# A change to a kernel

A Trainium2 kernel in raw Bass. Each change is traced through the code before it is run; then its result is given, and at the end why.

## The inputs

From the reference program:

~~~python
D_MODEL = 1024
BATCH = 1
SEQ = 256
DEPTH = 2
EPS = 1e-6
ROPE_THETA = 10000.0
NEG_INF = -1e30
D_FF = 2816
N_BRANCH = 3
MIX_WIDTH = 512
MLA_HEADS = 8
MLA_Q_RANK = 256
MLA_KV_RANK = 128
MLA_NOPE = 64
MLA_ROPE = 32
MLA_V = 64
MLA_QK = MLA_NOPE + MLA_ROPE
ATTN_BLOCK_Q = 128
GDN_HEADS = 4
GDN_DK = 128
GDN_DV = 128
GDN_CONV = 4
GDN_CHUNK = 64
MOBA_HEADS = 8
MOBA_DH = 64
MOBA_BLOCK = 256
MOBA_TOPK = 3
MOBA_QCHUNK = 64
IN_SPLITS = (
    MLA_Q_RANK,
    MLA_KV_RANK,
    MLA_ROPE,
    GDN_HEADS * GDN_DK,
    GDN_HEADS * GDN_DK,
    GDN_HEADS * GDN_DV,
    GDN_HEADS,
    GDN_HEADS,
    GDN_HEADS * GDN_DV,
    3 * MOBA_HEADS * MOBA_DH,
    N_BRANCH * D_MODEL,
)
D_IN = sum(IN_SPLITS)
SC_GROUPS = 8
SC_WIDTH = 512
SC_WIDTH_CONV = 3
CF_GROUPS = 8
CF_WIDTH = 512
CF_WIDTH_CONV = 31
EV_IN = 3 * SC_WIDTH + 2 * CF_WIDTH
EV_OUT_IN = SC_WIDTH + CF_WIDTH
LRU_HEADS = 8
LRU_WIDTH = 512
LRU_BLOCK = LRU_WIDTH // LRU_HEADS
LRU_CONV = 4
LRU_C = 8.0
def setup_inputs(seed=0):
    out = dict(first_inputs(seed))
    for name, value in second_inputs(seed + 1).items():
        if name != "x":
            out[name + "_2"] = value
    return out
def setup_inputs(seed=0):
    import zlib
    import numpy as np
    out = dict(_drawn_inputs(seed))
    spreads = {}
    factors = {'ffa_norm': 2.938,
     'mla_cq_norm': 8.0,
     'mla_ckv_norm': 8.0,
     'mla_q_norm': 8.0,
     'mla_k_norm': 8.0,
     'gdn_out_norm': 4.845,
     'moba_q_norm': 8.0,
     'moba_k_norm': 8.0,
     'ffb_norm': 3.761,
     'ev_cf_conv_b_2': 20.542,
     'ev_cf_ln_g_2': 21.388,
     'ev_cf_ln_b_2': 64.0,
     'od_lru_conv_b_2': 200.0,
     'od_lru_ba_2': 200.0,
     'od_lru_bx_2': 200.0,
     'od_q_norm_g_2': 143.672,
     'od_k_norm_g_2': 154.743,
     'ffn_conv_b_2': 64.0,
     'mix_norm_g_2': 2.86,
     'ffn_norm_g_2': 8.0,
     'od_lru_wa_2': 47.504,
     'od_lru_wx_2': 29.104,
     'od_lru_lam_2': 48.304,
     'od_lru_conv_w_2': 8.0}
    for name, (base, spread) in spreads.items():
        noise = np.random.default_rng([zlib.crc32(name.encode()), seed]).standard_normal(out[name].shape)
        drawn = base * np.exp(spread * noise) if base else spread * noise
        out[name] = jnp.asarray(drawn.astype(out[name].dtype))
    for name, factor in factors.items():
        out[name] = (out[name] * factor).astype(out[name].dtype)
    return out
~~~

## The kernel

This version passes the check below. Parts that the changes do not touch are left out, as marked.

~~~python
from contextlib import ExitStack
import numpy as np
import concourse.bass as bass
from concourse import mybir
F32 = mybir.dt.float32
F32R = mybir.dt.float32r
ACT = mybir.ActivationFunctionType
ALU = mybir.AluOpType
AX = mybir.AxisListType
PART = 128
TOK = 256
TT = TOK // PART
DM = 1024
KC = DM // PART
FF = 2816
FT = FF // PART
DEPTH = 2
EPS = 1e-6
NEG = -1e30
UC = 1024
RAW = 3
SLOTS = 6
AHEAD = SLOTS - 1
WARM = 16
MH, MD = 8, 64
LH, LN, LR, LV = 8, 64, 32, 64
LD = LN + LR
QR, KVR = 256, 128
GH, GD, GK = 4, 128, 4
CFK, SCK = 31, 3
TAP_STEP = 4
TAP_ROWS = PART // TAP_STEP
TAP_GROUPS = -(-CFK // TAP_STEP)
UPAD = TOK + TAP_STEP * TAP_GROUPS
USPAN = UPAD - TAP_STEP
DG, DH, DD = 3, 4, 64
DW = DG * DH * DD
# ... lines 38 to 43 stand in the diff
SUM_NORMS = tuple(sorted(FFN_NORMS + MIX_NORMS))
FFN_UNITS = (("ffa", 0), ("ffb", 0), ("ffa", 1), ("ffb", 1), ("ffn", 0), ("ffn", 1))
RAW_MIXES = (0,)
def plan():
    at, n = {}, 0
    def run(name, count):
        nonlocal n
        at[name] = n
        n += count
    for l in range(DEPTH):
        run(("ffa", l), 3 * FT)
        run(("small", l), 4)
        run(("gdn", l), 12)
        run(("z", l), 4)
        run(("moba", l), 12)
        run(("gates_a", l), 8)
        run(("gates_b", l), 8)
        run(("up", l), 3)
        run(("gates_c", l), 8)
        run(("branch", l), 12)
        run(("out", l), 8)
        run(("ffb", l), 3 * FT)
    run("ev_in", 20)
    run("ev_out", 8)
    run(("ffn", 0), 3 * FT)
    run("lru_in", 8)
    run("dil_in", 18)
# ... lines 71 to 76 left out
def order():
    seq, pos = [], {}
    def take(name, units):
        pos[name] = len(seq)
        seq.extend(units)
# ... lines 82 to 129 left out
CONST, N_CONST = columns(
    [("ident", 128), ("tri", 128), ("id64", 64), ("m0", 64), ("m0t", 64), ("mt", (LEVELS - 2) * 64), ("causal", 128),
     ("cosm", TT * 32), ("sinm", TT * 32), ("cosl", TT * 16), ("sinl", TT * 16), ("rows", TAP_ROWS)])
LATE, N_LATE = columns([("dneg", 9 * 128), ("wa", 512), ("wx", 512)])
def constants():
    out, late = np.zeros((PART, N_CONST), np.float32), np.zeros((PART, N_LATE), np.float32)
# ... lines 136 to 141 left out
    put("rows", (i % TAP_ROWS == np.arange(TAP_ROWS)[None, :]).astype(np.float32))
# ... lines 143 to 171 left out
class Events:
    def __init__(self, sem, steps):
        self.sem, self.steps, self.done = sem, {s: n for n, s in enumerate(steps)}, 0
# ... lines 175 to 196 left out
def build(nc, stream, params, consts, late_in, x_in, out):
    with ExitStack() as ctx:
        def sb(name, shape, dt=F32):
            return ctx.enter_context(nc.sbuf_tensor(name, shape, dt))
        def sem(name):
            return ctx.enter_context(nc.semaphore(name))
        raw = sb("raw", [PART, RAW, UC])
        w_hi = sb("w_hi", [PART, SLOTS, UC], F32R)
        w_lo = sb("w_lo", [PART, SLOTS, UC], F32R)
        x = sb("x", [PART, KC, TOK])
        tmp = sb("tmp", [PART, KC, TOK])
        a_both = sb("a_both", [PART, 20, 2, TOK], F32R)
        a_hi, a_lo = a_both[:, :, 0, :], a_both[:, :, 1, :]
        par = sb("par", [PART, N_HALVED + N_WHOLE])
        con = sb("con", [PART, N_CONST])
        ones = sb("ones", [PART, PART])
        nhalf = sb("nhalf", [PART, 64])
        sc = sb("sc", [PART, 512])
        diag = sb("diag", [PART, TOK])
        gates = sb("gates", [PART, 24, TOK])
        arena = sb("arena", [PART, 13184])
        ps = ctx.enter_context(nc.psum_tensor("ps", [PART, 8, 512], F32))
        raw_loaded = [sem(f"raw_loaded{i}") for i in range(RAW)]
        params_loaded, gain_loaded, stored = sem("params_loaded"), sem("gain_loaded"), sem("stored")
        x_loaded = [sem(f"x_loaded{i}") for i in range(KC // 2)]
        bank_done = sem("bank_done")
        consts_set, halved = sem("consts_set"), sem("halved")
        hi_ready, split_ready, unit_used = sem("hi_ready"), sem("split_ready"), sem("unit_used")
        consts_loaded = sem("consts_loaded")
        sq_sum, rrow_ready, gs_ready = sem("sq_sum"), sem("rrow_ready"), sem("gs_ready")
        lo_copied, gu_added = sem("lo_copied"), sem("gu_added")
        xg_hi, xg_ready = sem("xg_hi"), sem("xg_ready")
        x_ready, sq_ready, stat_ready, var_ready = sem("x_ready"), sem("sq_ready"), sem("stat_ready"), sem("var_ready")
        rs_ready, diag_ready, bc_ready = sem("rs_ready"), sem("diag_ready"), sem("bc_ready")
        hn_ready, h_hi_ready, h_ready = sem("hn_ready"), sem("h_hi_ready"), sem("h_ready")
        gate_act, gu_ready, gu_hi_ready, gu_split = sem("gate_act"), sem("gu_ready"), sem("gu_hi_ready"), sem("gu_split")
        conv_in, conv_used = sem("conv_in"), sem("conv_used")
        dve_chain, act_chain, pool_chain = sem("dve_chain"), sem("act_chain"), sem("pool_chain")
        loop_chain = sem("loop_chain")
        cb_ready, conv_ready, silu_th = sem("cb_ready"), sem("conv_ready"), sem("silu_th")
        z_th, zs_ready, m_ready, gate_evac = sem("z_th"), sem("zs_ready"), sem("m_ready"), sem("gate_evac")
        scores_ready, nmax_ready, exp_done, p_ready = sem("scores_ready"), sem("nmax_ready"), sem("exp_done"), sem("p_ready")
        pt_ps, pt_ready, o_ready, o_hi, o_split = sem("pt_ps"), sem("pt_ready"), sem("o_ready"), sem("o_hi"), sem("o_split")
        merge_read, mix_ready, mix_hi, mix_split = sem("merge_read"), sem("mix_ready"), sem("mix_hi"), sem("mix_split")
        pe_ev = [Events(sem("pe_step"), PE_STEPS)]
        dve_ev = [Events(sem("dve_step"), DVE_STEPS)]
        act_ev = [Events(sem("act_step"), ACT_STEPS)]
        pool_ev = [Events(sem("pool_step"), POOL_STEPS)]
        PE, DV, AC, PO = pe_ev[0], dve_ev[0], act_ev[0], pool_ev[0]
        PE2, DV2 = Events(sem("pe_step2"), PE2_STEPS), Events(sem("dve_step2"), DVE2_STEPS)
# ... lines 247 to 253 stand in the diff
        d_scores, d_nmax, d_exp, d_p = sem("d_scores"), sem("d_nmax"), sem("d_exp"), sem("d_p")
        d_ptps, d_pt, d_o, d_hi, d_lo = sem("d_ptps"), sem("d_pt"), sem("d_o"), sem("d_hi"), sem("d_lo")
        def before(t):
            return t - sum(n < t for n in FFN_NORMS)
        def wide_tiles(F):
            return (FT - 3) * (F // FT) + F % FT - 1
        def gate_at(l, i):
            return POS["gates", l] + i if i < EARLY_GATES else POS["late_gates", l] + i - EARLY_GATES
        def fill_at(l, fill):
            kind, i = fill
            return gate_at(l, i) if kind == "g" else POS["branch_gdn", l] + i
        def pair_stats(p):
            return [sc[:, 448 + 16 * p + 4 * i:452 + 16 * p + 4 * i] for i in range(4)]
        def half(name, i=0, n=1):
            lo, _ = HALVED[name]
            return par[:, lo + i:lo + i + n]
        def whole(name, i=0, n=1):
            lo, _ = WHOLE[name]
            return par[:, N_HALVED + lo + i:N_HALVED + lo + i + n]
        def const(name, i=0, n=None):
            lo, hi = CONST[name]
            return con[:, lo + i:(hi if n is None else lo + i + n)]
        ident = const("ident")
        def bank(b, lo=0, hi=512):
            return ps[:, b, lo:hi]
        def flat(ap):
            return ap.rearrange("p a b -> p (a b)")
        def over(ap, n):
            return ap.unsqueeze(2).broadcast_to([PART, ap.shape[1], n])
        def each(ap, n):
            return ap.unsqueeze(1).broadcast_to([PART, n, ap.shape[1]])
# ... lines 285 to 325 left out
        cn = tmpf[:, 768:1536].rearrange("p (a b) -> p a b", b=QR + KVR)
        sA, sB = reg(6144, 1024), gup[:, 2048:3072]
        qTl = arena[0:LD, 6144:8192].rearrange("p (a b) -> p a b", b=TOK)
        kTl = tmp[0:LD, :, :]
        th2, a2, gu2 = reg(0, 2, TOK), reg(512, 2, TOK), reg(1024, 2, TOK)
        msum, mB = reg(4096, 4, 512), reg(0, 2, 512)
        gh2 = reg(1536, 2, TOK)
        gus = reg(2048, 2, 512)
        rrow = reg(3072, TOK)
        ssum = reg(3328, 2, TOK)
        glo = reg(3840, 2, TOK)
        F2 = 2 * DEPTH * FT
        gflat = gates[:, :, :].rearrange("p a b -> p (a b)")
        late = gflat[:, 0:N_LATE]
        dneg = late[:, 0:9 * 128].rearrange("p (a b) -> p a b", b=3 * 128)
        gr = lambda lo, *d: (gflat[:, lo:lo + int(np.prod(d))] if len(d) == 1 else
                             gflat[:, lo:lo + int(np.prod(d))].rearrange("p (a b) -> p a b", b=d[-1]))
        ub = reg(0, 4, UPAD)
        cf = reg(1152, 4, TOK)
        cx = reg(2176, 4, TOK + SCK - 1)
        csb = reg(3208, 4, TOK)
        ysc = reg(4232, 4, TOK)
        o2 = reg(5256, 8, TOK)
        lnth = reg(7304, 4, TOK)
        ur = reg(8328, 4 * TAP_STEP, USPAN)
        er, er2 = tmp[:, 4, :], tmp[:, 5, :]
        ev_pair = [reg(4232 + 512 * i, 512) for i in range(2)]
# ... lines 353 to 358 stand in the diff
        qkv = reg(3088, TT, 3 * DW)
        Pd = [reg(7696, 3, 384), reg(8848, 3, 384)]
        PTd = [reg(10000, 3, 384), reg(11152, 3, 384)]
        dsq = {"k": reg(10000, TT, DW), "q": reg(10000 + 2 * DW, TT, DW)}
        dil = {"k": qkv[:, :, DW:2 * DW], "q": qkv[:, :, 0:DW]}
        dss = {"k": sc[:, 352:376], "q": sc[:, 376:400]}
        drs = {"k": sc[:, 400:424], "q": sc[:, 424:448]}
        dgain = sc[:, 448:449]
        qTd, kTd = reg(0, 6, TOK), reg(1536, 6, TOK)
        thr, thi, aa = gr(2200, 4, TOK), gr(3224, 4, TOK), gr(4248, 4, TOK)
        tqb, gin = tmp[:, 0:4, :], tmp[:, 4:8, :]
        block = ctx.enter_context(nc.Block())
        @block.sync
        def _(sp):
            g0 = N_HALVED + WHOLE["ffa", 0][0]
            sp.dma_start(par[:, g0:g0 + KC], params[:, g0:g0 + KC]).then_inc(gain_loaded, 16)
            for i in range(2):
                sp.dma_start(x[:, 2 * i:2 * i + 2, :], x_in[:, 2 * i:2 * i + 2, :]).then_inc(x_loaded[i], 16)
            sp.dma_start(raw[:, 1, :], stream[1]).then_inc(raw_loaded[1], 16)
            sp.dma_start(raw[:, 2, :], stream[2]).then_inc(raw_loaded[2], 16)
            def load(u):
                sp.wait_ge(split_ready, u - RAW + 1)
                sp.dma_start(raw[:, u % RAW, :], stream[STREAM[u]]).then_inc(raw_loaded[u % RAW], 16)
            def load_ffn(n0):
                for u in range(max(n0, RAW), n0 + 4):
                    load(u)
                if n0 == 0:
                    sp.dma_start(con[:], consts).then_inc(consts_loaded, 16)
                with sp.Fori(0, FT - 2) as r:
                    for i, shift in enumerate((1, 1, -2)):
                        u = n0 + 4 + i
                        sp.wait_ge(split_ready, 3 * r + u - RAW + 1)
                        sp.dma_start(raw[:, u % RAW, :], stream[bass.ds(3 * r + u + shift, 1)].rearrange("o p n -> (o p) n")
                                     ).then_inc(raw_loaded[u % RAW], 16)
# ... lines 393 to 403 stand in the diff
                load_ffn(n0)
# ... lines 405 to 411 stand in the diff
                sp.dma_start(out[:, c, :], x[:, c, :]).then_inc(stored, 16)
            sp.wait_ge(stored, 16 * KC)
            sp.wait_ge(late_loaded, 16)
        @block.scalar
        def _(act):
            chain = [0]
            def link(ins):
                chain[0] += 1
                ins.then_inc(act_chain, 1)
                act.wait_ge(act_chain, chain[0])
            def split(u, j=0):
                if u >= UNITS:
                    return
                act.wait_ge(raw_loaded[u % RAW], 16 * (u // RAW + 1 + 2 * j))
                if u >= SLOTS:
                    act.wait_ge(unit_used, u - SLOTS + 1 + 6 * j)
                nc.scalar.activation(w_hi[:, u % SLOTS, :], raw[:, u % RAW, :], ACT.Copy).then_inc(hi_ready, 1)
            def norm(t):
                for c in range(KC):
                    act.wait_ge(x_ready, 8 * (t - 1) + c + 1)
                    nc.scalar.activation(tmp[:, c, :], x[:, c, :], ACT.Square).then_inc(sq_ready, 1)
                for c in range(KC):
                    act.wait_ge(hn_ready, 8 * before(t) + c + 1)
                    nc.scalar.activation(a_hi[:, c, :], tmp[:, c, :], ACT.Copy).then_inc(h_hi_ready, 1)
            def mix_norm(l, t):
                for c in range(KC):
                    act.wait_ge(x_ready, 8 * (t - 1) + c + 1)
# ... lines 439 to 542 left out
            def attention(l, kind, chunk, scale, rs=None):
                n0 = 8 * l + 4 * kind
                for j in range(4):
                    for f in FILLS[kind][j][0]:
# ... lines 547 to 552 left out
                    f, = FILLS[kind][j][1]
# ... lines 554 to 559 left out
                f = LAST_FILL[kind]
# ... lines 561 to 563 left out
            def mixer(l):
# ... lines 565 to 614 left out
                def moba_split(*units):
                    for i in units:
# ... lines 617 to 715 left out
                            if n == 2:
                                late_gate(n)
                        exp_scores(8 * l + 4, None, sc[:, 192:208])
                        late_gate(3)
                    act.wait_ge(*PE.at(l, name))
                    v = ps[0:LD, b:b + 2, :].rearrange("p b (h t) -> p (b h) t", t=TOK)
                    if gain is None:
                        nc.scalar.activation(o, v, ACT.Copy).then_inc(*AC.sig(l, name))
                    else:
                        nc.scalar.activation(o, v, ACT.Copy, scale=gain).then_inc(*AC.sig(l, name))
                attention(l, 1, 8, None, sc[:, 192:208])
                for dp in range(4):
                    split(POS["branch_mla", l] + dp + AHEAD)
                    if dp:
                        mix_high(l, dp - 1)
                mix_high(l, 3)
                for k in range(KC):
                    split(POS["out", l] + k + AHEAD)
            def mix_high(l, dp):
                act.wait_ge(mix_ready, 4 * l + dp + 1)
                nc.scalar.activation(a_hi[:, 2 * dp:2 * dp + 2, :], msum[:, dp, :].rearrange("p (a b) -> p a b", b=TOK), ACT.Copy).then_inc(mix_hi, 1)
            def current_tap(F, p, j=0):
                lo = HALVED["fconv", (F - F2) // FT][0] + 4 * ((F - F2) % FT)
                w = par[:, lo + 2:lo + 3] if isinstance(j, int) else par[:, bass.ds(lo + 2 + 8 * j, 1)]
                b = par[:, lo + 3:lo + 4] if isinstance(j, int) else par[:, bass.ds(lo + 3 + 8 * j, 1)]
                act.wait_ge(gs_ready, F + 1 + 2 * j)
                nc.scalar.activation(gh2[:, p, :], gus[:, p, 0:TOK], ACT.Identity, scale=w, bias=b).then_inc(conv_in, 1)
# ... lines 743 to 752 stand in the diff
                        e = nc.scalar.activation(cf[:, i, :], bank(2 + p, (i % 2) * TOK, (i % 2 + 1) * TOK), ACT.Identity,
                                                 scale=0.5, bias=whole("cfbias", i))
                    e.then_inc(*AC2.sig(0, f"cf{p}"))
                for i in range(4):
                    u = n0 + 8 + 2 * i
                    if i < 3:
                        split(u + AHEAD)
                    if i in (1, 2):
                        conv_out(i - 1)
                    split(u + 1 + AHEAD)
                    if i == 2:
                        split(u + 2 + AHEAD)
                        for p in range(2):
                            act.wait_ge(*DV2.at(0, f"cen{p}"))
                            nc.scalar.activation(flat(tmp[:, 2 * p:2 * p + 2, :]), flat(cf[:, 2 * p:2 * p + 2, :]), ACT.Square
                                                 ).then_inc(*AC2.sig(0, f"lnsq{p}"))
                b0, e0 = n0 + 16, POS["ev_out"]
                split(b0 + AHEAD)
                split(b0 + 1 + AHEAD)
                def ysc_high(q):
                    act.wait_ge(b_read, q + 1)
                    nc.scalar.activation(a_hi[:, 8 + 2 * q:10 + 2 * q, :], o2[:, 2 * q:2 * q + 2, :], ACT.Copy).then_inc(*AC2.sig(0, f"ysc_hi{q}"))
                ysc_high(0)
                split(b0 + 2 + AHEAD); split(b0 + 3 + AHEAD)
                ysc_high(1)
                split(e0 + AHEAD); split(e0 + 1 + AHEAD)
                for p in range(2):
# ... lines 780 to 789 left out
            def odd():
# ... lines 791 to 803 left out
                def dil_split(*units):
                    for i in units:
# ... lines 806 to 891 left out
            for l in range(DEPTH):
# ... lines 893 to 898 left out
                if l:
                    lo, hi = HALVED["cfconv"]
                    for j in range(TAP_STEP):
                        act.dma_start(wrep[TAP_ROWS * j:TAP_ROWS * (j + 1), :, :],
                                      params[:, lo:hi].rearrange("(q c) n -> c q n", c=TAP_ROWS)).then_inc(taps_loaded, 16)
                ffn(POS["ffb", l], F); F += FT
            for i, mix in enumerate((even, odd)):
# ... lines 906 to 916 left out
        def _(pool):
# ... lines 918 to 952 left out
            n_taps = 4 * TAP_STEP * TAP_GROUPS
            pool.wait_ge(mix_ready, 4 * DEPTH)
            nc.gpsimd.memset(wcomp, 0.0).then_inc(taps_set, 1)
            pool.wait_ge(taps_loaded, 16 * TAP_STEP)
            pool.wait_ge(taps_set, 1)
            for j in range(TAP_STEP):
                r, m = slice(TAP_ROWS * j, TAP_ROWS * (j + 1)), len(range(j, CFK, TAP_STEP))
                for i in range(4):
                    o = wcomp[r, TAP_STEP * TAP_GROUPS * i:TAP_STEP * TAP_GROUPS * (i + 1)].rearrange("p (q g) -> p q g", g=TAP_GROUPS)
                    nc.gpsimd.tensor_copy(o[:, :, 0:m], wrep[r, :, CFK * i + j:CFK * (i + 1):TAP_STEP]).then_inc(taps_set, 1)
            pool.wait_ge(taps_set, 1 + 4 * TAP_STEP)
            for c in range(4):
                part = slice(n_taps // 4 * c, n_taps // 4 * (c + 1))
                nc.gpsimd.tensor_tensor(wtap[:, part, :], each(const("rows"), n_taps // 4), over(wcomp[:, part], TAP_ROWS), ALU.mult
# ... lines 967 to 977 left out
        def _(dve):
# ... lines 979 to 988 left out
            V.memset(ones[:], 1.0).then_inc(consts_set, 1)
            def split(u, j=0):
                if u >= UNITS:
                    return
                dve.wait_ge(hi_ready, u + 1 + 6 * j)
                V.tensor_tensor(w_lo[:, u % SLOTS, :], raw[:, u % RAW, :], w_hi[:, u % SLOTS, :], ALU.subtract
                                ).then_inc(split_ready, 1)
            def update(t, units, factor, gain=None, mixer=None):
                for c in range(KC):
                    if c < KC - 2:
                        dve.wait_ge(bank_done, 3 * (t - 1) + c // 2 + 1)
                    else:
                        dve.wait_ge(unit_used, units)
                    V.scalar_tensor_tensor(x[:, c, :], bank(c // 2, (c % 2) * TOK, (c % 2 + 1) * TOK), factor, x[:, c, :],
                                           ALU.mult, ALU.add).then_inc(x_ready, 1)
                    if mixer is not None and c >= 2:
                        mixer_low(mixer, t, c - 2)
                if gain:
                    for c in range(KC):
                        gained_low(t, c, gain)
                    square_sums(t)
            def square_sums(t):
                dve.wait_ge(sq_ready, 8 * t + 8)
                link(V.tensor_tensor(tmp[:, 0:4, :], tmp[:, 0:4, :], tmp[:, 4:8, :], ALU.add))
                V.tensor_tensor(ssum, tmp[:, 0:2, :], tmp[:, 2:4, :], ALU.add).then_inc(sq_sum, 1)
            def variance(t, b=6):
# ... lines 1015 to 1024 stand in the diff
                    dve.wait_ge(gain_loaded, 16)
                    dve.wait_ge(x_loaded[c // 2], 16)
                else:
                    dve.wait_ge(x_ready, 8 * (t - 1) + c + 1)
                V.scalar_tensor_tensor(a_lo[:, c, :], x[:, c, :], whole(gain, c), a_hi[:, c, :], ALU.mult, ALU.subtract
                                       ).then_inc(h_ready, 1)
            def norm(t, gain):
                variance(t)
                scales(t)
                def low(c):
                    dve.wait_ge(h_hi_ready, 8 * t + c + 1)
                    V.tensor_tensor(a_lo[:, c, :], tmp[:, c, :], a_hi[:, c, :], ALU.subtract).then_inc(h_ready, 1)
                for c in range(KC):
                    V.scalar_tensor_tensor(tmp[:, c, :], x[:, c, :], whole(gain, c), bank(7, 0, TOK), ALU.mult, ALU.mult
                                           ).then_inc(hn_ready, 1)
                    if c >= 2:
                        low(c - 2)
                low(KC - 2)
                low(KC - 1)
            def scaled_narrow(p, u_end):
                dve.wait_ge(unit_used, u_end)
                V.tensor_tensor(gus[:, p, :].rearrange("p (a b) -> p a b", b=TOK), bank(4 + 2 * p).rearrange("p (a b) -> p a b", b=TOK),
                                each(rrow, 2), ALU.mult).then_inc(gs_ready, 1)
            def added(p, W, j=0):
                dve.wait_ge(lo_copied, W + 2 * j)
                V.tensor_tensor(gus[:, p, :].rearrange("p (a b) -> p a b", b=TOK), ps[:, 4 + 2 * p:6 + 2 * p, 0:TOK], glo, ALU.add
# ... lines 1051 to 1056 left out
            def mix_norm(l, t):
# ... lines 1058 to 1063 left out
                scales(t)
# ... lines 1065 to 1090 left out
            def ffn(n0, F0, t, conv=False):
# ... lines 1092 to 1126 left out
                scales(t)
# ... lines 1128 to 1161 left out
            def score_max(g, scale, rs=None):
# ... lines 1163 to 1165 left out
                link(V.tensor_tensor(v, v, const("causal").unsqueeze(1).unsqueeze(1).broadcast_to([PART, 2, 2, 128]), ALU.add))
# ... lines 1167 to 1200 left out
            def attention(l, kind, chunk, scale, rs=None):
                n0 = 8 * l + 4 * kind
                if kind:
                    score_max(n0, scale, rs)
                for j in range(4):
                    first, (second,) = FILLS[kind][j]
                    if j < 3:
                        normalise(n0 + j)
                    if j or kind:
                        for f in first:
                            split(fill_at(l, f) + AHEAD)
                    if kind == 0 and j == 0:
# ... lines 1213 to 1215 left out
                    if kind == 0 and j == 0:
# ... lines 1217 to 1220 left out
                    if kind == 0 and j == 2:
                        normalise(n0 + 3)
                    if kind == 0 and j in (1, 2):
                        rope_tables(l, j)
                    if kind and j:
# ... lines 1226 to 1228 left out
                    if kind and j == 2:
                        normalise(n0 + 3)
                    if kind:
                        merge(l, 2 * j)
                o_low(n0 + 3, chunk + 3)
                split(fill_at(l, LAST_FILL[kind]) + AHEAD)
                if kind:
# ... lines 1236 to 1239 left out
            def rope_tables(l, j):
                for name in (("mlaq", "mlak")[j - 1],):
                    gain = whole((name, l), LN, LR).rearrange("p (s d) -> p s d", s=2).unsqueeze(1).broadcast_to([PART, TT, 2, 16])
                    for o, tab in zip(tabs[name], ("cosl", "sinl")):
                        n = tick(V.tensor_tensor(o.rearrange("p t (s d) -> p t s d", s=2),
                                                 const(tab).rearrange("p (t d) -> p t d", t=TT).unsqueeze(2).broadcast_to([PART, TT, 2, 16]),
# ... lines 1246 to 1264 left out
            def mixer(l):
# ... lines 1266 to 1281 left out
                beta, sp, g = sc[:, 104:112], sc[:, 232:240], sc[:, 240:248]
                def latents(p):
                    if p < 0:
# ... lines 1285 to 1288 left out
                        log1p(sc[:, 64:72], sp, sc[:, 248:256], sc[:, 256:264], sc[:, 264:272])
                        link(V.scalar_tensor_tensor(sp, sc[:, 32:40], 0.0, sp, ALU.max, ALU.add))
                        ea = sc[:, 56:60]
                        tick(V.scalar_tensor_tensor(g[:, 0:4], sp[:, 0:4], -1.0, ea, ALU.mult, ALU.mult))
                        V.scalar_tensor_tensor(g[:, 4:8], sp[:, 4:8], -1.0, ea, ALU.mult, ALU.mult).then_inc(*DV.sig(l, "g"))
# ... lines 1294 to 1331 left out
                def moba_split(*units):
                    for i in units:
# ... lines 1334 to 1346 left out
                for name in ("mobaq", "mobak"):
                    gain = whole((name, l), 0, MD).rearrange("p (s d) -> p s d", s=2).unsqueeze(1).broadcast_to([PART, TT, 2, 32])
                    for o, tab in zip(mtabs[name], ("cosm", "sinm")):
                        tick(V.tensor_tensor(o.rearrange("p t (s d) -> p t s d", s=2),
                                             const(tab).rearrange("p (t d) -> p t d", t=TT).unsqueeze(2).broadcast_to([PART, TT, 2, 32]),
# ... lines 1352 to 1407 left out
                def moba_step(m):
                    if m == 1:
                        dve.wait_ge(*AC.at(l, "mobasq"))
                        for q, r in enumerate((sA, sB)):
# ... lines 1412 to 1484 left out
                V.tensor_tensor(O, O, over(sc[:, 152:160], 128), ALU.mult).then_inc(*DV.sig(l, "on"))
# ... lines 1486 to 1506 left out
                for o, tab in zip(rP, tabs["mlaq"]):
                    n = tick(V.tensor_tensor(o.rearrange("p (t h d) -> p t h d", t=TT, d=LR), qr, tab.unsqueeze(2).broadcast_to([PART, TT, LH, LR]), ALU.mult))
# ... lines 1509 to 1515 left out
                V.tensor_tensor(kl[:, :, LN:LD].rearrange("p (t h) d -> p t h d", t=TT), kr.unsqueeze(2).broadcast_to([PART, TT, LH, LR]),
                                halves(rk).unsqueeze(3).broadcast_to([PART, TT, LH, LR]), ALU.mult).then_inc(*DV.sig(l, "mlak"))
                link(V.tensor_reduce(ssq, qsq.rearrange("p (a b) -> p a b", b=LD), AX.X, ALU.add))
                V.tensor_scalar(ssq, ssq, 1.0 / LD, EPS, ALU.mult, ALU.add).then_inc(*DV.sig(l, "mlavarq"))
                split(gc + 1 + AHEAD)
                for n in range(2, 4):
                    split(gc + n + AHEAD)
                dve.wait_ge(*PO.at(l, "mlarsq"))
                link(V.tensor_scalar(sc[:, 192:208], sc[:, 192:208], LD ** -0.5, None, ALU.mult))
                attention(l, 1, 8, None, sc[:, 192:208])
                for dp in range(4):
                    split(POS["branch_mla", l] + dp + AHEAD)
                    merge(l, 8 + dp)
                    dve.wait_ge(mix_hi, 4 * l + dp + 1)
                    V.tensor_tensor(a_lo[:, 2 * dp:2 * dp + 2, :], msum[:, dp, :].rearrange("p (a b) -> p a b", b=TOK), a_hi[:, 2 * dp:2 * dp + 2, :],
                                    ALU.subtract).then_inc(mix_split, 1)
                for k in range(KC):
                    split(POS["out", l] + k + AHEAD)
            def taps2(F, p, j=0):
                lo = HALVED["fconv", (F - F2) // FT][0] + 4 * ((F - F2) % FT)
                w = [par[:, lo + k:lo + k + 1] if isinstance(j, int) else par[:, bass.ds(lo + k + 8 * j, 1)] for k in range(2)]
                dve.wait_ge(conv_in, F - F2 + 1 + 2 * j)
                V.scalar_tensor_tensor(gh2[:, p, 1:], gus[:, p, 0:TOK - 1], w[1], gh2[:, p, 1:], ALU.mult, ALU.add
                                       ).then_inc(loop_chain2, 1)
                dve.wait_ge(loop_chain2, F - F2 + 1 + 2 * j)
                V.scalar_tensor_tensor(gh2[:, p, 2:], gus[:, p, 0:TOK - 2], w[0], gh2[:, p, 2:], ALU.mult, ALU.add
                                       ).then_inc(conv_used, 1)
            def gating2(F, p, j=0):
                dve.wait_ge(gate_act, F + 1 + 2 * j)
                V.scalar_tensor_tensor(a2[:, p, :], th2[:, p, :], 1.0, gh2[:, p, :], ALU.add, ALU.mult
# ... lines 1546 to 1557 stand in the diff
                n0 = POS["ev_in"]
# ... lines 1559 to 1572 stand in the diff
                def short_in(i):
                    dve.wait_ge(unit_used, n0 + 10 + 2 * i)
                    b = EV_BANK[4 + i]
                    V.tensor_tensor(csb[:, i, :], bank(b, 0, TOK), er2, ALU.mult).then_inc(sc_copy, 1)
                    dve.wait_ge(sc_copy, i + 1)
                    V.tensor_tensor(cx[:, i, SCK - 1:], csb[:, i, :], bank(b, TOK, 512), ALU.mult
                                    ).then_inc(pair_read, 1)
                n = [0] * 4
                b0, e0 = n0 + 16, POS["ev_out"]
                def short_taps(q):
                    for k in range(SCK):
                        for i in (2 * q, 2 * q + 1):
                            w = whole("scconv", SCK * i + k)
                            if k == 0:
                                dve.wait_ge(pair_read, 5 + i)
                                n[i] = tick(V.tensor_scalar(ysc[:, i, :], cx[:, i, 0:TOK], w, None, ALU.mult))
                            else:
                                need(n[i])
                                n[i] = tick(V.scalar_tensor_tensor(ysc[:, i, :], cx[:, i, k:k + TOK], w, ysc[:, i, :], ALU.mult, ALU.add))
                def short_scaled(q):
                    need(n[2 * q + 1])
                    n[2 * q] = n[2 * q + 1] = tick(V.tensor_tensor(ysc[:, 2 * q:2 * q + 2, :], ysc[:, 2 * q:2 * q + 2, :], each(er, 2), ALU.mult))
                def short_out(q):
                    dve.wait_ge(unit_used, b0 + 2 + 2 * q)
                    need(n[2 * q + 1])
                    V.tensor_tensor(flat(o2[:, 2 * q:2 * q + 2, :]), flat(ysc[:, 2 * q:2 * q + 2, :]), bank(6 + q), ALU.mult
                                    ).then_inc(b_read, 1)
# ... lines 1600 to 1656 left out
            def odd(t):
# ... lines 1658 to 1686 left out
                sp = sc[:, 296:300]
                log1p(sc[:, 292:296], sp, sc[:, 248:252], sc[:, 256:260], sc[:, 264:268])
                link(V.scalar_tensor_tensor(sp, sc[:, 284:288], 0.0, sp, ALU.max, ALU.add))
                V.tensor_scalar(sp, sp, -4.0, None, ALU.mult).then_inc(*DV2.sig(0, "sp4"))
# ... lines 1691 to 1796 left out
            for i, (mix, end) in enumerate(((even, POS["ev_out"] + 8), (odd, POS["od_out"] + 6))):
# ... lines 1798 to 1808 left out
        def _(pe):
# ... lines 1810 to 1821 left out
            def ffn_spread(t):
                pe.wait_ge(diag_ready, t + 1)
                mm(bank(5, 0, TOK), ones[:], diag[:]).then_inc(bc_ready, 1)
# ... lines 1825 to 1831 left out
            def mix_spread(t):
                pe.wait_ge(diag_ready, t + 1)
                mm(bank(7, 0, TOK), ones[:], diag[:]).then_inc(bc_ready, 1)
            def norm(t):
# ... lines 1836 to 1842 left out
                mm(bank(7, 0, TOK), ones[:], diag[:]).then_inc(bc_ready, 1)
# ... lines 1844 to 1978 left out
            def attention(l, kind, q, k, v, lead):
                n0 = 8 * l + 4 * kind
# ... lines 1981 to 1996 left out
                def pv(j):
                    g = n0 + j
                    pe.wait_ge(pt_ready, g + 1)
                    if g == n0 and kind == 0:
# ... lines 2001 to 2012 left out
                for j in range(4):
                    for f in FILLS[kind][j][0]:
                        fill(l, f)
                    if j < 3:
                        if kind and j == 1:
# ... lines 2018 to 2020 left out
                    for f in FILLS[kind][j][1]:
                        fill(l, f)
                    pv(j)
                fill(l, LAST_FILL[kind])
            def mixer(l, t):
                ev = lambda s, st: pe.wait_ge(*s.at(l, st))
# ... lines 2027 to 2031 left out
                for i in range(12):
                    if i == 4:
                        ev(DV, "g")
# ... lines 2035 to 2041 left out
                ev(AC, "cn")
                ev(DV, "cumcp")
# ... lines 2044 to 2055 left out
                ev(AC, "gsq")
# ... lines 2057 to 2063 left out
                ev(DV, "c_lo")
                for b in range(8):
                    i = mm(bank(6 + b // 4, 128 * (b % 4), 128 * (b % 4) + 128), sc[:, 240 + b:241 + b].broadcast_to([PART, 128]), const("tri"))
# ... lines 2067 to 2079 left out
                ev(DV, "A")
                blocks(2, lambda o, tt, h: nc.tensor.transpose(o, A[:, 4 * tt + h, :], ident), "AT")
                ev(DV, "gvar")
                blocks(0, lambda o, tt, h: nc.tensor.transpose(o, vT(tt, h), ident), "vtok")
                ev(DV, "Et")
                blocks(6, lambda o, tt, h: nc.tensor.transpose(o, kT(tt, h), ident), "ktok")
                ev(AC, "AT")
                blocks(2, lambda o, tt, h: mm(o, qT(tt, h), kT(tt, h)), "QK")
                ev(DV, "kgd")
                z_unit(0)
                z_unit(1)
                ev(DV, "QK")
                pe.wait_ge(m_ready, 3 * l + 3)
                blocks(4, lambda o, tt, h: nc.tensor.transpose(o, QK[:, 4 * tt + h, :], ident), "QKT")
                ev(DV, "vb")
                ev(DV, "XT0")
# ... lines 2096 to 2100 left out
                for m in range(1, LEVELS - 1):
                    ev(PO, ("ATM", m))
                    if m > 1:
                        ev(DV, ("X", m - 1))
# ... lines 2105 to 2109 left out
                    ev(AC, ("U", m))
                    if m > 1:
                        ev(DV, ("T", m - 1))
                    small(2, lambda o, r, b: mm(o, XTh[r, b, :], U[r, b, :]), ("X", m),
                          halves if m < LEVELS - 2 else halves[0::2])
                    if m == 1:
                        ev(AC, "QKT")
                    small(4, lambda o, r, b: mm(o, U[r, b, :], XTh[r, b, :]), ("T", m))
                m = LEVELS - 1
                ev(DV, ("X", m - 1))
# ... lines 2120 to 2123 left out
                ev(AC, ("U", m))
                ev(DV, ("T", m - 1))
# ... lines 2126 to 2128 left out
                ev(DV, ("T", LEVELS - 1))
# ... lines 2130 to 2133 left out
                ev(DV, "vn0")
                four(3, lambda o, h: mm(o, kgd[:, h, :], VN[:, h, :]), "S1")
                ev(AC, "wT")
                four(2, lambda o, h: mm(o, QKT[:, h, :], VN[:, h, :]), "ob0")
                gate_unit(l, 5)
                ev(DV, "S1")
# ... lines 2140 to 2147 left out
                ev(DV, "mobaqk")
                ev(AC, "O0")
                moba_turn(1, "mobakT")
                ev(DV, "vn1")
                four(0, lambda o, h: mm(o, QKT[:, 4 + h, :], VN[:, 4 + h, :]), "ob1")
                gate_unit(l, 6)
                ev(DV, "O1")
                moba_turn(0, "mobaT")
                gate_unit(l, 7)
                def state_turn():
                    ev(DV, "on")
# ... lines 2159 to 2163 left out
                ev(AC, "mobaT")
# ... lines 2165 to 2170 left out
                ev(DV, "c_lo")
# ... lines 2172 to 2202 left out
                ev(AC, "qcopy")
                gate_unit(l, EARLY_GATES + 1)
                ev(DV, "qrope")
                turned("qT0", ql, 4, 0)
                ev(AC, "vcopy")
                turned("qT1", ql, 2, 4)
                ev(DV, "mlak")
                turned("kT0", kl, 0, 0)
                gate_unit(l, EARLY_GATES + 2)
                ev(AC, "kT0")
                attention(l, 1, lambda n: qTl[:, n, :], lambda n: kTl[:, n, :], lambda tt, n: vl[:, tt, 64 * n:64 * n + 64],
                          (lambda: gate_unit(l, EARLY_GATES + 3), lambda: turned("kT1", kl, 4, 4)))
                pe.wait_ge(o_split, 8 * l + 8)
                for dp in range(4):
                    branch_unit(l, 8 + dp)
                for k in range(KC):
                    pe.wait_ge(mix_split, 4 * l + k // 2 + 1)
                    km(POS["out", l] + k, k, k == 0, k == KC - 1)
            def even(t):
                n0 = POS["ev_in"]
                def pair_unit(i):
                    b = EV_BANK[i]
                    if i >= 5:
                        pe.wait_ge(pair_read, i - 2)
                    if i == 0:
                        fm_pair(n0, b, t)
                        return
                    for q in range(2):
# ... lines 2231 to 2237 stand in the diff
                            for q in range(TAP_STEP):
                                b, r = TAP_STEP * i + q, slice(TAP_ROWS * q, TAP_ROWS * (q + 1))
                                e = mm(ps[r, 2 + p, (i % 2) * TOK:(i % 2 + 1) * TOK], wtap[:, TAP_GROUPS * b + g, :],
                                       ur[:, b, TAP_STEP * g:TAP_STEP * g + TOK], start=(g == 0 and i % 2 == 0),
                                       stop=(g == TAP_GROUPS - 1), skip_group_check=True)
                    e.then_inc(*PE2.sig(0, f"cf{p}"))
                def b_unit(i):
                    pe.wait_ge(pair_read, 6)
                    fm(n0 + 16 + i, bank(6 + i // 2, (i % 2) * TOK, (i % 2 + 1) * TOK))
                for i in range(5):
                    pair_unit(i)
                pe.wait_ge(taps_set, 5 + 4 * TAP_STEP)
                conv(0)
                pair_unit(5)
                conv(1)
                pair_unit(6)
                for i in range(4):
                    pe.wait_ge(*AC2.at(0, f"cf{i // 2}"))
                    e = mm(bank(4, 0, TOK), ones[:], cf[:, i, :], start=(i == 0), stop=(i == 3))
                e.then_inc(*PE2.sig(0, "mean"))
                pair_unit(7)
                for c in range(4):
                    pe.wait_ge(*AC2.at(0, f"lnsq{c // 2}"))
                    for j in range(TT):
                        e = mm(bank(5, j, j + 1), tmp[:, c, 128 * j:128 * j + 128], ones[:, 0:1], start=(c == 0 and j == 0),
                               stop=(c == 3), skip_group_check=True)
                e.then_inc(*PE2.sig(0, "lnstat"))
# ... lines 2265 to 2270 left out
                pe.wait_ge(pair_read, 8)
# ... lines 2272 to 2375 left out
            for i, mix in enumerate((even, odd)):
# ... lines 2377 to 2380 left out
def kernel(**inputs):
# ... lines 2382 to 2384 left out
    stream = np.zeros((UNITS, PART, UC), np.float32)
# ... lines 2386 to 2432 left out
    params = np.zeros((PART, N_HALVED + N_WHOLE), np.float32)
# ... lines 2434 to 2472 left out
    args = [nc.dram_tensor(k, v.shape, F32, kind="ExternalInput").ap() for k, v in arrays.items()]
    args.append(nc.dram_tensor("out", (PART, KC, TOK), F32, kind="ExternalOutput").ap())
# ... lines 2475 to 2477 left out
~~~

## The check

Each version is built for the chip and then run in the instruction-level simulator with its race detector on. The run must end, and the outputs must be finite and agree with the reference within bounds. A version can fail by a data race, a semaphore race, a deadlock, NaN or inf, wrong values, a read of memory that it has not written, or a refusal by the build. The simulator fills memory that was never written with NaN and refuses most reads of bytes that still belong to an earlier tile.

## Change 1, to the kernel above

~~~diff
--- before.py
+++ after.py
@@ -38,6 +38,7 @@
 LK = 4
 SMALL = QR + KVR + LR + 2 * GH
 LEVELS = 7
+EV_SPLITS = ((0, 1, 2), (3, 4), (5, 6), (7,))
 EV_BANK = (4, 6, 7, 0, 1, 7, 0, 1)
 FFN_NORMS = (0, 2, 3, 5, 6, 7, 9)
 MIX_NORMS = (1, 4)
@@ -247,7 +248,7 @@
         AC2, PO2 = Events(sem("act_step2"), ACT2_STEPS), Events(sem("pool_step2"), POOL2_STEPS)
         late_loaded, loop_chain2 = sem("late_loaded"), sem("loop_chain2")
         taps_loaded, taps_set = sem("taps_loaded"), sem("taps_set")
-        u_spread = [sem(f"u_spread{i}") for i in range(2)]
+        u_stored, u_spread = [sem(f"u_stored{i}") for i in range(2)], [sem(f"u_spread{i}") for i in range(2)]
         ev_scaled = sem("ev_scaled")
         cf_th, sc_copy, pair_read, b_read = sem("cf_th"), sem("sc_copy"), sem("pair_read"), sem("b_read")
         lru_copy, dil_copy = sem("lru_copy"), sem("dil_copy")
@@ -353,6 +354,7 @@
         wtap = gr(0, 4 * TAP_STEP * TAP_GROUPS, TAP_ROWS)
         wrep = gr(4096, TAP_STEP, 4 * CFK)
         wcomp = gr(4592, 4 * TAP_STEP * TAP_GROUPS)
+        upad = nc.dram_tensor("upad", (4 * PART, UPAD), F32, kind="Internal").ap()
         lx = reg(0, 4, TOK + LK - 1)
         lg = reg(1040, 4, TOK)
         xc = reg(2064, 4, TOK)
@@ -393,11 +395,11 @@
                 for u in range(n0 + 3 * FT - 2, n0 + 3 * FT):
                     load(u)
             def spread_u(p):
-                sp.wait_ge(pair_read, 2 * p + 2)
+                sp.wait_ge(u_stored[p], 16)
                 for j in range(TAP_STEP):
-                    for q in range(TAP_STEP):
-                        sp.dma_start(ur[TAP_ROWS * j:TAP_ROWS * (j + 1), 8 * p + q:8 * p + 8:TAP_STEP, :],
-                                     ub[TAP_ROWS * q:TAP_ROWS * (q + 1), 2 * p:2 * p + 2, j:j + USPAN]).then_inc(u_spread[p], 16)
+                    sp.dma_start(ur[TAP_ROWS * j:TAP_ROWS * (j + 1), 8 * p:8 * p + 8, :],
+                                 upad.rearrange("(b c) s -> c b s", c=TAP_ROWS)[:, 8 * p:8 * p + 8, j:j + USPAN]
+                                 ).then_inc(u_spread[p], 16)
             ev = POS["ev_in"]
             starts = sorted(POS[k] for k in FFN_UNITS)
             for n0, end in zip(starts, starts[1:] + [UNITS]):
@@ -405,7 +407,7 @@
                 for u in range(n0 + 3 * FT, end):
                     load(u)
                     for p in range(2):
-                        if u == ev + 11 + 4 * p:
+                        if u == ev + 13 + 4 * p:
                             spread_u(p)
             for c in range(KC):
                 sp.wait_ge(x_ready, 8 * (NORMS - 1) + c + 1)
@@ -743,10 +745,18 @@
             def even():
                 n0 = POS["ev_in"]
                 split(n0 - 1 + AHEAD)
-                for i in range(4):
-                    split(n0 + 2 * i + AHEAD); split(n0 + 2 * i + 1 + AHEAD)
+                def store_u(p):
+                    act.wait_ge(pair_read, 2 * p + 2)
+                    act.dma_start(upad.rearrange("(i p) s -> p i s", p=PART)[:, 2 * p:2 * p + 2, :], ub[:, 2 * p:2 * p + 2, :]
+                                  ).then_inc(u_stored[p], 16)
+                for i, units in enumerate(EV_SPLITS):
+                    if i == 2:
+                        store_u(0)
+                    for k in units:
+                        split(n0 + k + AHEAD)
                     act.wait_ge(ev_scaled, i + 1)
                     nc.scalar.activation(lnth[:, i, :], ev_pair[i % 2][:, TOK:512], ACT.Tanh, scale=0.5).then_inc(cf_th, 1)
+                store_u(1)
                 def conv_out(p):
                     act.wait_ge(*PE2.at(0, f"cf{p}"))
                     for i in (2 * p, 2 * p + 1):
@@ -1015,10 +1025,12 @@
                 dve.wait_ge(stat_ready, t + 1)
                 V.tensor_scalar(sc[:, 2:4], bank(b, 0, 2), 1.0 / DM, EPS, ALU.mult, ALU.add).then_inc(var_ready, 1)
             def scales(t):
+                diagonals(t)
+                dve.wait_ge(bc_ready, t + 1)
+            def diagonals(t):
                 dve.wait_ge(rs_ready, t + 1)
                 V.tensor_scalar(diag[:, 0:128], ident, sc[:, 4:5], None, ALU.mult)
                 V.tensor_scalar(diag[:, 128:256], ident, sc[:, 5:6], None, ALU.mult).then_inc(diag_ready, 1)
-                dve.wait_ge(bc_ready, t + 1)
             def gained_low(t, c, gain):
                 dve.wait_ge(h_hi_ready, 8 * t + c + 1)
                 if t == 0:
@@ -1546,12 +1558,15 @@
                                        ).then_inc(loop_chain, 1)
                 dve.wait_ge(loop_chain, F + 1 + 2 * j)
                 V.tensor_tensor(gu2[:, p, :], a2[:, p, :], gus[:, p, TOK:512], ALU.mult).then_inc(gu_ready, 1)
-            def token_factors(t, n0, rr):
+            def token_factors(t, n0, rr, early):
                 split(n0 - 1 + AHEAD)
                 split(n0 + AHEAD)
                 variance(t, 5)
                 split(n0 + 1 + AHEAD)
-                scales(t)
+                diagonals(t)
+                if early:
+                    split(n0 + 2 + AHEAD)
+                dve.wait_ge(bc_ready, t + 1)
                 V.tensor_copy(rr, bank(5, 0, TOK)).then_inc(rrow_ready, 1)
                 dve.wait_ge(rrow_ready, FFN_NORMS.index(t) + 1)
             def even(t):
@@ -1559,14 +1574,15 @@
                 tick(V.memset(ub[:, :, 0:CFK - 1], 0.0))
                 tick(V.memset(ub[:, :, TOK + CFK - 1:], 0.0))
                 tick(V.memset(cx[:, :, 0:SCK - 1], 0.0))
-                token_factors(t, n0, er)
+                token_factors(t, n0, er, True)
                 link(V.tensor_tensor(er2, er, er, ALU.mult))
                 for i in range(4):
                     dve.wait_ge(unit_used, n0 + 2 * i + 2)
                     V.tensor_tensor(ev_pair[i % 2].rearrange("p (a b) -> p a b", b=TOK),
                                     bank(EV_BANK[i]).rearrange("p (a b) -> p a b", b=TOK), each(er, 2), ALU.mult).then_inc(ev_scaled, 1)
                     if i:
-                        split(n0 + 2 * i + AHEAD); split(n0 + 2 * i + 1 + AHEAD)
+                        for k in EV_SPLITS[i]:
+                            split(n0 + k + AHEAD)
                     dve.wait_ge(cf_th, i + 1)
                     V.scalar_tensor_tensor(ub[:, i, CFK - 1:TOK + CFK - 1], lnth[:, i, :], 1.0, ev_pair[i % 2][:, 0:TOK], ALU.add, ALU.mult
                                            ).then_inc(pair_read, 1)
@@ -2231,7 +2247,7 @@
                         fm(n0 + 2 * i + q, bank(b, q * TOK, (q + 1) * TOK), middle=None if i > 1 else
                            (lambda: ffn_stat(t)) if q == 0 else (lambda: ffn_spread(t)))
                 def conv(p):
-                    pe.wait_ge(u_spread[p], 16 * TAP_STEP ** 2)
+                    pe.wait_ge(u_spread[p], 16 * TAP_STEP)
                     pe.wait_ge(pair_read, 4)
                     for i in (2 * p, 2 * p + 1):
                         for g in range(TAP_GROUPS):
~~~

### Trace

1. The hunks in order.
- `EV_SPLITS`: units 0..7 regrouped as 3, 2, 2, 1.
- Two semaphores, `u_stored[0..1]`.
- `upad`: a DRAM tensor of (512, 288), kind Internal.
- SP `spread_u`: waits `u_stored[p]`, then 4 DMAs from `upad` into `ur` replace 16 DMAs from `ub`.
- Spread trigger: `ev + 13 + 4p` replaces `ev + 11 + 4p`.
- ACT `even`: splits regrouped, `store_u(p)` added (ACT-queue DMA `ub` to `upad`).
- DVE `scales`: divided into `diagonals` plus the `bc_ready` wait.
- `token_factors`: gains `early`, which splits unit n0+2+AHEAD before `bc_ready`.
- DVE `even`: the same grouping in the loop.
- PE `conv`: waits `16 * TAP_STEP` in place of `16 * TAP_STEP ** 2`.

2. Sizes. `TAP_GROUPS` = ceil(31/4) = 8, `UPAD` = 256 + 32 = 288, `USPAN` = 284. `ub` is four tiles of 288. The store's two sides are both [128, 2, 288]. Each spread reads [32, 8, 284] from columns `j:j + USPAN`; at j = 3 it ends at 287, inside 288. The destination `ur[32j:32j+32, 8p:8p+8, :]` has the same shape.

3. Does the round trip through DRAM keep the mapping? Row of `upad` is 128i + p. Under `"(b c) s -> c b s"` with c = 32, the row is 32b + c, so with p = 32q + c, b = 4i + q. Hence `ur[32j+c, 4i+q, s] = ub[32q+c, i, s+j]`. The removed code put `ub[32q.., 2p:2p+2]` at blocks 8p+q and 8p+q+4, which is 4i+q for i = 2p, 2p+1. The values are identical.

4. Are all bytes of `upad` written before being read? `store_u(0)` fills rows 0..255; the p = 0 spread reads b = 0..7, the same rows. `store_u(1)` fills 256..511 for b = 8..15. Inside `ub`, columns 0..29 and 286..287 come from the memsets, and 30..285 from the `ub[:, i, CFK - 1:TOK + CFK - 1]` write. Both memsets precede, on DVE, the `pair_read` increments that `act.wait_ge(pair_read, 2 * p + 2)` meets, and `link` runs between them. The Trainium skill calls VectorE strict FIFO.

5. Ordering DRAM write to DRAM read. The Trainium skill's DMA page says that only the full completion semaphore orders two DMAs. Each `u_stored[p]` has a single DMA with 16, and SP waits 16 before issuing any spread; no other increment goes to it. `u_spread[p]` receives 4 × 16 = 64, and `conv` waits 16 × 4 = 64, the full count. Separate semaphores per p prevent mixing.

6. Unit sets. ACT: -1, then 0,1,2 | 3,4 | 5,6 | 7. DVE: -1, 0, 1 in `token_factors`, 2 through `early`, then 3,4 at i = 1, 5,6 at i = 2, 7 at i = 3. Both orders ascend without gaps or repeats, so the counts on `hi_ready` and `split_ready` still name the right units. The next ACT split is `n0 + 8 + AHEAD`, as before.

7. Can the early split block? Unit n0+7 on ACT needs `unit_used` ≥ n0+7-6+1 = n0+2. PE gets there through `fm_pair(n0, ...)`, before `ffn_stat` and `ffn_spread` in units n0+2 and n0+3. Its raw load needs `split_ready` ≥ n0+5, met by n0+4 = n0-1+AHEAD. ACT does split 2 before waiting on `ev_scaled`. The diagonals are already issued, so PE's spread is not held by this split. No cycle arises.

8. Trips of the loop. i = 0: DVE waits `unit_used` n0+2, signals `ev_scaled` 1, waits `cf_th` 1; ACT reaches tanh 0 after split 2. i = 1: `unit_used` n0+4; DVE splits 3, 4; ACT needs `unit_used` n0+3 and n0+4. Then tanh 1 gives `cf_th` 2 and DVE gives `pair_read` 2. i = 2: ACT's `store_u(0)` waits that 2, which needs nothing later from ACT; splits 5, 6 need n0+5 and n0+6, while PE's unit n0+5 uses split 0. i = 3: split 7, `cf_th` 4, `pair_read` 4, `store_u(1)`. Each wait is met by an earlier action.

9. Does SP's later trigger hold back PE's `conv(0)`? Load ev+13 needs `split_ready` ≥ ev+11, so unit ev+10 = 5 + AHEAD. That split needs `unit_used` n0+5, long before `conv(0)`, which follows pair 4 (unit n0+9). The spread then waits only for the ACT store, which was issued ahead of split 5.

10. For p = 1, load ev+17 needs splits through ev+14 = 9 + AHEAD. ACT issues splits 8 and 9 ahead of `conv_out(0)`, needing `unit_used` n0+8 and n0+9, both given by pair 4 before `conv(0)`. The DVE lines placing splits 8 and 9 are left out. PE's pair 6, placed after `conv(1)`, uses unit n0+13 = 8 + AHEAD. No printed line shows split 9 held behind `conv(1)`; this remains the thinnest spot.

11. Is some other caller of `token_factors` missing `early`? It evaluates `FFN_NORMS.index(t)`; with norms 0..9 in sequence, `odd` is norm 8, absent from `(0, 2, 3, 5, 6, 7, 9)`, so a call there would raise already. `RAW_MIXES = (0,)` names only the even mix, and `ffn` holds its own `scales(t)`.

12. Overwrites. `ur` ends at 8328 + 16 × 284 = 12872, under 13184, starting where `lnth` ends (8328). `ub` ends at 1152, where `cf` starts. `cf` and the later steps follow `conv`, whose `u_spread` implies the store has finished reading. `ev_pair[0]` is rewritten at i = 2 after `cf_th` 1, and `ysc`, which overlays both halves, comes after `cf_th` 4.

13. `scales` expands to the same instructions as before for every other norm. `act.dma_start` is already used for `wrep`, and HWDGE from ACT accepts plain copies; no cast or PSUM operand appears.

14. Weighing. No fault appears in the printed lines. The riskiest new access is SP's read of `upad`, closed by `sp.wait_ge(u_stored[p], 16)`; a residual risk is a deadlock at ev+17 from the unseen DVE splits. The version is expected to pass.

Verdict before the run: it passes the check (chance of passing: 87 in 100).

### Result

The version passed the check. It also gave the right result on a Trainium2 chip.

## Why change 1 passed

A near version failed with a semaphore race:

~~~text
SemaphoreRace: Activation (I-2592) increments semaphore 176:u_stored from 16 to 32 and is not ordered after SP (I-593)'s wait for it >= 16, which can be met by Activation (I-2577) (incremented it to 16) and also by this update: on hardware the wait may pass after either.
~~~

From that version to this one:

~~~diff
--- before.py
+++ after.py
@@ -249,5 +249,5 @@
         late_loaded, loop_chain2 = sem("late_loaded"), sem("loop_chain2")
         taps_loaded, taps_set = sem("taps_loaded"), sem("taps_set")
-        u_stored, u_spread = sem("u_stored"), [sem(f"u_spread{i}") for i in range(2)]
+        u_stored, u_spread = [sem(f"u_stored{i}") for i in range(2)], [sem(f"u_spread{i}") for i in range(2)]
         ev_scaled = sem("ev_scaled")
         cf_th, sc_copy, pair_read, b_read = sem("cf_th"), sem("sc_copy"), sem("pair_read"), sem("b_read")
@@ -396,5 +396,5 @@
                     load(u)
             def spread_u(p):
-                sp.wait_ge(u_stored, 16 * (p + 1))
+                sp.wait_ge(u_stored[p], 16)
                 for j in range(TAP_STEP):
                     sp.dma_start(ur[TAP_ROWS * j:TAP_ROWS * (j + 1), 8 * p:8 * p + 8, :],
@@ -749,5 +749,5 @@
                     act.wait_ge(pair_read, 2 * p + 2)
                     act.dma_start(upad.rearrange("(i p) s -> p i s", p=PART)[:, 2 * p:2 * p + 2, :], ub[:, 2 * p:2 * p + 2, :]
-                                  ).then_inc(u_stored, 16)
+                                  ).then_inc(u_stored[p], 16)
                 for i, units in enumerate(EV_SPLITS):
                     if i == 2:
~~~

The delicate point is SP reading `upad` back right after ACT's queue has written it. Two stores, `store_u(0)` and `store_u(1)`, feed two spreads, and nothing printed makes the second store wait for SP's first `u_stored` wait: its own line waits only `pair_read` 4, and the ACT splits ahead of it need loads only up to ev+12, while SP's wait follows load ev+13. The passing version gives each store its own semaphore, `.then_inc(u_stored[p], 16)`, and SP waits `sp.wait_ge(u_stored[p], 16)`. One DMA alone can then meet each wait, and only with its full 16.

In the near version both stores incremented one `u_stored`, and SP waited `16 * (p + 1)`. The message names that: Activation (I-2592), the second store's update from 16 to 32, is not ordered after SP (I-593)'s wait for at least 16, which Activation (I-2577) can also meet. The differing lines are the declaration, the wait and the increment.

The checker's rule is that an increment which could also satisfy a wait must be ordered after that wait or after the increments that the wait counted; the second store's is ordered after neither. The skill's DMA page gives the hardware ground: two DMAs in flight on one semaphore can together fill a count before the first has fully landed. The spread would then read `upad` rows not yet written. The near version on a chip: not run.

The trace in hindsight. The forecast was right. Step 5 decided it: each `u_stored[p]` takes one DMA's 16, SP waits 16, and "Separate semaphores per p prevent mixing", which is the line the near version lacked.

Step 10 is false in "both given by pair 4": `unit_used` n0+8 is reached when unit n0+7 ends, which is pair 3; only n0+9 needs pair 4's first unit. The conclusion stands, since both precede `conv(0)`.

Step 4 leans on DVE's `link`, whose definition is left out. Step 11 guesses the norm numbering for `odd`. Step 10 admits the DVE lines for splits 8 and 9 are left out; the completed run settles its deadlock doubt at ev+17.

To carry over. When a change sends data through DRAM with several DMAs on one queue and a wait is for less than the total on its semaphore, check that the wait can be met only by its own DMAs: either a separate semaphore, or the later DMA ordered after the earlier wait or after the earlier DMA's completion.
